# Final combine phase: residual additions of three late tiles moved from the Vector engine to GpSimd, with new semaphore counts and a later normalisation order

A Trainium2 kernel in raw Bass, reviewed for correctness before it was run.

## The reference

~~~python
import jax, jax.numpy as jnp
from jax import lax
import numpy as np
D_MODEL = 1024
BATCH = 1
SEQ = 1024
DEPTH = 1
DEC_BATCH = 1
DEC_SEQ = 32
PAST_LEN = 1024
CHUNK = 64
D_MIX = D_MODEL
RET_HEADS = 4
RET_DK = 128
RET_DV = 128
HG_HEADS = 4
HG_DK = 128
HG_DV = 128
RET_QK = RET_HEADS * RET_DK
RET_W = RET_HEADS * RET_DV
HG_QK = HG_HEADS * HG_DK
HG_W = HG_HEADS * HG_DV
IN_SIZES = (RET_QK, RET_QK, RET_W, RET_W, HG_QK, HG_QK, HG_W, HG_W)
D_IN = RET_QK * 2 + RET_W * 2 + HG_QK * 2 + HG_W * 2
N_GROUPS = 4
EXP_PER_GROUP = 4
N_EXPERTS = N_GROUPS * EXP_PER_GROUP
TOP_K = 2
D_EXPERT = 512
ROPE_BASE = 10000.0
EPS = 1e-6
kernel_name = "hymba_retention_hgrn2_hmoe_stream_step"
def rmsnorm(x, g):
    xf = x.astype(jnp.float32)
    y = xf * lax.rsqrt(jnp.mean(xf * xf, axis=-1, keepdims=True) + EPS)
    return (y * g.astype(jnp.float32)).astype(x.dtype)
def head_rmsnorm(o, g):
    H, dv = o.shape[2], o.shape[3]
    y = o * lax.rsqrt(jnp.mean(o * o, axis=-1, keepdims=True) + EPS)
    return y * g.astype(jnp.float32).reshape(H, dv)
def rotary(x, pos):
    half = x.shape[-1] // 2
    inv = 1.0 / (ROPE_BASE ** (jnp.arange(half, dtype=jnp.float32) / half))
    ang = pos.astype(jnp.float32)[:, None] * inv[None, :]
    cos = jnp.cos(ang)[None, :, None, :]
    sin = jnp.sin(ang)[None, :, None, :]
    x1 = x[..., :half].astype(jnp.float32)
    x2 = x[..., half:].astype(jnp.float32)
    return jnp.concatenate([x1 * cos - x2 * sin, x2 * cos + x1 * sin], axis=-1)
def retention_log_decay():
    return jnp.log(1.0 - jnp.exp2(-5.0 - jnp.arange(RET_HEADS, dtype=jnp.float32)))
def retention_chunk(S, q, k, v):
    L = q.shape[1]
    lg = retention_log_decay()
    j = jnp.arange(L, dtype=jnp.float32)
    diff = j[:, None] - j[None, :]
    D = jnp.where(diff[None] >= 0, jnp.exp(jnp.maximum(diff, 0.0)[None] * lg[:, None, None]), 0.0)
    A = jnp.einsum('blhk,bmhk->bhlm', q, k) * D[None]
    intra = jnp.einsum('bhlm,bmhv->blhv', A, v)
    inter_dec = jnp.exp((j[:, None] + 1.0) * lg[None, :])
    inter = jnp.einsum('blhk,bhkv->blhv', q, S) * inter_dec[None, :, :, None]
    k_dec = k * jnp.exp((L - 1.0 - j)[:, None] * lg[None, :])[None, :, :, None]
    S_new = jnp.exp(L * lg)[None, :, None, None] * S + jnp.einsum('blhk,blhv->bhkv', k_dec, v)
    return S_new, intra + inter
def hgrn2_chunk(S, q, k, v, logf):
    L = q.shape[1]
    b = jnp.cumsum(logf, axis=1)
    inter = jnp.einsum('blhk,bhkv->blhv', q * jnp.exp(b), S)
    causal = jnp.tril(jnp.ones((L, L), dtype=bool))
    diff = b[:, :, None] - b[:, None, :]
    dec = jnp.exp(jnp.where(causal[None, :, :, None, None], diff, -jnp.inf))
    A = jnp.einsum('blhk,bmhk,blmhk->bhlm', q, k, dec)
    intra = jnp.einsum('bhlm,bmhv->blhv', A, v)
    bl = b[:, -1]
    k_dec = k * jnp.exp(bl[:, None] - b)
    S_new = jnp.exp(bl)[..., None] * S + jnp.einsum('blhk,blhv->bhkv', k_dec, v)
    return S_new, intra + inter
def run_chunks(step, S0, seqs):
    T = seqs[0].shape[1]
    S0 = S0.astype(jnp.float32)
    if T <= CHUNK:
        return step(S0, *seqs)
    nc = T // CHUNK
    def to_chunks(a):
        return jnp.moveaxis(a.reshape((a.shape[0], nc, CHUNK) + a.shape[2:]), 1, 0)
    S, ys = lax.scan(lambda S, xs: step(S, *xs), S0, tuple(to_chunks(a) for a in seqs))
    ys = jnp.moveaxis(ys, 0, 1)
    return S, ys.reshape((ys.shape[0], T) + ys.shape[3:])
def split_cols(a, sizes):
    out, start = [], 0
    for s in sizes:
        out.append(a[..., start:start + s])
        start += s
    return out
def token_mixer(h, s_ret, s_hg, pos, W_in, ret_norm_g, hg_norm_g, lb, W_out):
    B, T, _ = h.shape
    proj = h @ W_in
    rq, rk, rv, rg, hq, hf, hi, hgt = split_cols(proj, IN_SIZES)
    q_r = rotary(rq.reshape(B, T, RET_HEADS, RET_DK), pos)
    k_r = rotary(rk.reshape(B, T, RET_HEADS, RET_DK), pos) * (RET_DK ** -0.5)
    v_r = rv.reshape(B, T, RET_HEADS, RET_DV)
    s_ret_new, o_r = run_chunks(retention_chunk, s_ret, (q_r, k_r, v_r))
    o_r = head_rmsnorm(o_r, ret_norm_g).reshape(B, T, RET_W) * jax.nn.silu(rg.astype(jnp.float32))
    z = hf.astype(jnp.float32)
    lb = lb.astype(jnp.float32)
    logf = jnp.log(lb + (1.0 - lb) * jax.nn.sigmoid(z)).reshape(B, T, HG_HEADS, HG_DK)
    k_h = ((1.0 - lb) * jax.nn.sigmoid(-z)).reshape(B, T, HG_HEADS, HG_DK)
    q_h = hq.reshape(B, T, HG_HEADS, HG_DK) * (HG_DK ** -0.5)
    v_h = hi.reshape(B, T, HG_HEADS, HG_DV)
    s_hg_new, o_h = run_chunks(hgrn2_chunk, s_hg, (q_h, k_h, v_h, logf))
    o_h = head_rmsnorm(o_h, hg_norm_g).reshape(B, T, HG_W) * jax.nn.silu(hgt.astype(jnp.float32))
    o = jnp.concatenate([o_r, o_h], axis=-1).astype(h.dtype)
    return o @ W_out, s_ret_new, s_hg_new
def hier_moe(h, W_rg, b_rg, W_re, b_re, W_gate_e, W_up_e, W_down_e):
    B, T, D = h.shape
    xt = h.reshape(B * T, D)
    pg = jax.nn.softmax((xt @ W_rg + b_rg).astype(jnp.float32), axis=-1)
    g_w, g_idx = lax.top_k(pg, 1)
    g_w, g_idx = g_w[:, 0], g_idx[:, 0]
    el = (xt @ W_re + b_re).astype(jnp.float32).reshape(-1, N_GROUPS, EXP_PER_GROUP)
    el_sel = jnp.einsum('ng,nge->ne', jax.nn.one_hot(g_idx, N_GROUPS, dtype=jnp.float32), el)
    pe = jax.nn.softmax(el_sel, axis=-1)
    e_w, e_loc = lax.top_k(pe, TOP_K)
    e_w = e_w / jnp.sum(e_w, axis=-1, keepdims=True)
    w = g_w[:, None] * e_w
    e_idx = g_idx[:, None] * EXP_PER_GROUP + e_loc
    combine = jnp.sum(jax.nn.one_hot(e_idx, N_EXPERTS, dtype=jnp.float32) * w[..., None], axis=1)
    combine = combine.astype(xt.dtype)
    y = jnp.zeros_like(xt)
    for e in range(N_EXPERTS):
        hid = jax.nn.silu(xt @ W_gate_e[e]) * (xt @ W_up_e[e])
        y = y + combine[:, e:e + 1] * (hid @ W_down_e[e])
    return y.reshape(B, T, D)
def trunk(x, c, s_ret, s_hg, pos, W_ada, b_ada, norm1_g, norm2_g, W_in, ret_norm_g, hgrn_norm_g,
          hgrn_lb_logits, W_out, W_router_group, b_router_group, W_router_expert, b_router_expert,
          W_gate_e, W_up_e, W_down_e, final_norm_g):
    lb_all = jnp.cumsum(jax.nn.softmax(hgrn_lb_logits.astype(jnp.float32), axis=0), axis=0)
    new_r, new_h = [], []
    for l in range(DEPTH):
        mod = jax.nn.silu(c) @ W_ada[l] + b_ada[l]
        sh1, sc1, gt1, sh2, sc2, gt2 = jnp.split(mod[:, None, :], 6, axis=-1)
        h = rmsnorm(x, norm1_g[l]) * (1 + sc1) + sh1
        mix, sr, shg = token_mixer(h, s_ret[l], s_hg[l], pos, W_in[l], ret_norm_g[l], hgrn_norm_g[l],
                                   lb_all[l], W_out[l])
        x = x + (gt1 * mix).astype(x.dtype)
        h = rmsnorm(x, norm2_g[l]) * (1 + sc2) + sh2
        ff = hier_moe(h, W_router_group[l], b_router_group[l], W_router_expert[l], b_router_expert[l],
                      W_gate_e[l], W_up_e[l], W_down_e[l])
        x = x + (gt2 * ff).astype(x.dtype)
        new_r.append(sr)
        new_h.append(shg)
    return rmsnorm(x, final_norm_g), jnp.stack(new_r), jnp.stack(new_h)
def setup_inputs(seed: int = 0) -> dict:
    key = jax.random.key(seed)
    ks = jax.random.split(key, 24)
    f32 = jnp.float32
    D = D_MODEL
    n = lambda k, shape, s: jax.random.normal(k, shape, f32) * s
    return {
        'x_prompt': n(ks[0], (BATCH, SEQ, D), 1.0),
        'x_sample': n(ks[1], (DEC_BATCH, DEC_SEQ, D), 1.0),
        'c_prompt': n(ks[2], (BATCH, D), 1.0),
        'c_sample': n(ks[3], (DEC_BATCH, D), 1.0),
        'state_ret': n(ks[4], (DEPTH, DEC_BATCH, RET_HEADS, RET_DK, RET_DV), 1.0),
        'state_hgrn': n(ks[5], (DEPTH, DEC_BATCH, HG_HEADS, HG_DK, HG_DV), 1.0),
        'W_ada': n(ks[6], (DEPTH, D, 6 * D), 0.5 * D ** -0.5),
        'b_ada': n(ks[7], (DEPTH, 6 * D), 0.02),
        'norm1_g': 1.0 + n(ks[8], (DEPTH, D), 0.02),
        'norm2_g': 1.0 + n(ks[9], (DEPTH, D), 0.02),
        'W_in': n(ks[10], (DEPTH, D, D_IN), D ** -0.5),
        'ret_norm_g': 1.0 + n(ks[11], (DEPTH, RET_W), 0.02),
        'hgrn_norm_g': 1.0 + n(ks[12], (DEPTH, HG_W), 0.02),
        'hgrn_lb_logits': n(ks[13], (DEPTH + 1, HG_QK), 0.5),
        'W_out': n(ks[14], (DEPTH, D_MIX, D), D_MIX ** -0.5),
        'W_router_group': n(ks[15], (DEPTH, D, N_GROUPS), D ** -0.5),
        'b_router_group': n(ks[16], (DEPTH, N_GROUPS), 0.01),
        'W_router_expert': n(ks[17], (DEPTH, D, N_EXPERTS), D ** -0.5),
        'b_router_expert': n(ks[18], (DEPTH, N_EXPERTS), 0.01),
        'W_gate_e': n(ks[19], (DEPTH, N_EXPERTS, D, D_EXPERT), D ** -0.5),
        'W_up_e': n(ks[20], (DEPTH, N_EXPERTS, D, D_EXPERT), D ** -0.5),
        'W_down_e': n(ks[21], (DEPTH, N_EXPERTS, D_EXPERT, D), D_EXPERT ** -0.5),
        'final_norm_g': 1.0 + n(ks[22], (D,), 0.02),
    }
def reference(x_prompt, x_sample, c_prompt, c_sample, state_ret, state_hgrn, W_ada, b_ada, norm1_g,
              norm2_g, W_in, ret_norm_g, hgrn_norm_g, hgrn_lb_logits, W_out, W_router_group,
              b_router_group, W_router_expert, b_router_expert, W_gate_e, W_up_e, W_down_e,
              final_norm_g):
    Bp, Tp, _ = x_prompt.shape
    Ts = x_sample.shape[1]
    s_ret0 = jnp.zeros((DEPTH, Bp, RET_HEADS, RET_DK, RET_DV), jnp.float32)
    s_hg0 = jnp.zeros((DEPTH, Bp, HG_HEADS, HG_DK, HG_DV), jnp.float32)
    pos_p = jnp.arange(Tp, dtype=jnp.int32)
    y_prompt, state_ret_prompt, state_hgrn_prompt = trunk(
        x_prompt, c_prompt, s_ret0, s_hg0, pos_p, W_ada, b_ada, norm1_g, norm2_g, W_in, ret_norm_g,
        hgrn_norm_g, hgrn_lb_logits, W_out, W_router_group, b_router_group, W_router_expert,
        b_router_expert, W_gate_e, W_up_e, W_down_e, final_norm_g)
    pos_s = PAST_LEN + jnp.arange(Ts, dtype=jnp.int32)
    y_sample, state_ret_sample, state_hgrn_sample = trunk(
        x_sample, c_sample, state_ret, state_hgrn, pos_s, W_ada, b_ada, norm1_g, norm2_g, W_in,
        ret_norm_g, hgrn_norm_g, hgrn_lb_logits, W_out, W_router_group, b_router_group,
        W_router_expert, b_router_expert, W_gate_e, W_up_e, W_down_e, final_norm_g)
    return (y_prompt, y_sample, state_ret_prompt, state_hgrn_prompt, state_ret_sample, state_hgrn_sample)
_drawn_inputs = setup_inputs
def setup_inputs(seed=0):
    import zlib
    import numpy as np
    out = dict(_drawn_inputs(seed))
    spreads = {}
    factors = {'norm1_g': 2.866,
     'norm2_g': 5.837,
     'ret_norm_g': 8.0,
     'hgrn_norm_g': 8.0,
     'b_router_group': 8.0,
     'b_router_expert': 27.949,
     'final_norm_g': 7.836}
    for name, (base, spread) in spreads.items():
        noise = np.random.default_rng([zlib.crc32(name.encode()), seed]).standard_normal(out[name].shape)
        drawn = base * np.exp(spread * noise) if base else spread * noise
        out[name] = __import__('jax').numpy.asarray(drawn.astype(out[name].dtype))
    for name, factor in factors.items():
        out[name] = (out[name] * factor).astype(out[name].dtype)
    return out
~~~

## The kernel before

This version passed the check below.

Parts that the change does not touch are left out, as marked.

~~~python
from contextlib import ExitStack
import numpy as np
import concourse.bass as bass
from concourse import mybir
F32 = mybir.dt.float32
F32R = mybir.dt.float32r
I32 = mybir.dt.int32
ALU = mybir.AluOpType
ACT = mybir.ActivationFunctionType
AX = mybir.AxisListType.X
P = 128
D = 1024
KD = D // P
SEQ = 1024
DEC = 32
PAST = 1024
NTOK = SEQ + DEC
NP_T = SEQ // P
NT = NP_T + 1
HEADS = 4
D_IN = 4096
EPS = 1e-6
N_GROUPS = 4
PER_GROUP = 4
NE = N_GROUPS * PER_GROUP
F = 512
KF = F // P
CHUNKS = 12
RAW = 6
EARLY = 0
SET_OF = (0, 1, 2, 3, 3, 3, 4, 4, 4)
GROUPS = ((0, 2), (2, 4), (4, 7), (7, NT))
W_OUT_AT = (4, 5, 0, 1, 2, 3, 4, 5)
UNIT_AT = (2560, 1536, 3584, 2048, 0, 512, 1024, 3072)
SLOTS = 2 * NTOK
ROWS = SLOTS + NT * P
PIECE = NTOK // 3
SCALE = float(np.float32(128.0) ** np.float32(-0.5))
LEVELS = (64, 32, 16, 8, 4, 2, 1)
SMALL = 5
REST = DEC
COLS = 1 + (NTOK - P) // REST
PRIMED = 4
KEPT = dict(ident=P, ones=P, tri=P, iota=NE, limits=COLS - 1, place=NE, token=NT)
TABLES = dict(cos=NT * 64, sin=NT * 64, ret_decay=HEADS * P, q_decay=HEADS * P, level_mask=(SMALL + 1) * 32, own_block=P,
              k_decay=2 * HEADS, s_decay=2 * HEADS)
CONSTS = {**KEPT, **TABLES}
N_KEPT, N_TABLES = sum(KEPT.values()), sum(TABLES.values())
AT = {name: at for part in (KEPT, TABLES) for name, at in zip(part, np.cumsum([0, *part.values()]).tolist())}
# ... lines 50 to 84 left out
def allocate(nc, ctx, phase):
    def sb(name, shape, dt=F32):
        return ctx.enter_context(nc.sbuf_tensor(f"{phase}_{name}", shape, dt))
    def ps(name, shape):
        return ctx.enter_context(nc.psum_tensor(f"{phase}_{name}", shape, F32))
    def sem(name):
        return ctx.enter_context(nc.semaphore(f"{phase}_{name}"))
# ... lines 92 to 96 left out
def phase_condition(nc, s):
    with ExitStack() as ctx:
        sb, ps, sem = allocate(nc, ctx, "condition")
        XB, LB = 5, 2
# ... lines 101 to 112 left out
        ps_ada = [ps(f"ps_ada{n}", [P, 512]) for n in range(2)]
        of_tile = lambda t: t.rearrange("p (k l) -> p k l", l=P)
        ps_x = [ps(f"ps_x{n}", [P, 4, P]) for n in range(2)] + [of_tile(t) for t in s.ps_p]
        bank = [s.ps_p[0], s.ps_p[1], s.ps_d.rearrange("p c l -> p (c l)")]
# ... lines 117 to 130 left out
        LUMPS = (0, 2, 1, 3)
        tile_at = lambda p: p - 1 if p else NT - 1
        rows_of = lambda p: xt[:, (p - 1) % XB, :] if p else x_dec[:, :]
        @block.sync
        def _(sp):
# ... lines 136 to 289 left out
        def _(dve):
# ... lines 291 to 335 left out
            def sample(g):
# ... lines 337 to 339 left out
                dve.wait_ge(xhigh, NT)
                part = s.h_sample[:, k:k + 4, :]
                dve.tensor_tensor(part, h32[:, k:k + 4, SEQ:NTOK], gain[:, k:k + 4, 1:2].broadcast_to([P, 4, DEC]),
                                  ALU.mult).then_inc(h_done, 1)
                dve.wait_ge(h_done, 4 * g + 1)
                dve.tensor_tensor(part, part, mod_col[:, k:k + 4, 1:2].broadcast_to([P, 4, DEC]), ALU.add)\
                   .then_inc(h_done, 1)
            def shifted(k):
# ... lines 348 to 385 left out
def phase_mixers(nc, s):
    R = HEADS
    with ExitStack() as ctx:
        sb, ps, sem = allocate(nc, ctx, "mixers")
        raw = s.raw.rearrange("p u (k n) -> p u k n", k=KD)
        w_hi, w_lo = s.w_hi, s.w_lo
        high_of = lambda u: s.w0_hi[:, :, :] if u in (0, 3) else w_hi[:, :, u % 4, :]
        low_of = lambda u: s.w0_lo[:, :, :] if u in (0, 3) else w_lo[:, :, u % 4, :]
        log_f = sb("log_f", [P, NTOK])
        hk = sb("hk", [P, NTOK])
# ... lines 396 to 462 left out
        pieces = [slice(n * PIECE, (n + 1) * PIECE) for n in range(3)]
        tile_at = lambda i: i - 1 if i else NT - 1
        at = lambda i: tile_at(i) * P
        frames = lambda i: width(tile_at(i))
        def counts(e, g):
            n = {m: e.snap(g * m + PRIMED) for m in (1, 2, 8, 9, 12, 16, 32, 36, 64, 80)}
# ... lines 469 to 471 left out
        def _(sp):
            w_in = a["W_in"][0].rearrange("(k p) n -> p k n", p=P)
            w_ada = a["W_ada"][0].rearrange("(k p) n -> p k n", p=P)
            def load(g, u):
# ... lines 476 to 499 left out
                if u == 4:
                    if not isinstance(g, int):
                        sp.wait_ge(ss_stored, sp.snap(g * 32 + PRIMED))
                        carry(sp, idle)
# ... lines 504 to 516 left out
            def sample_states(g):
                val = lambda v: v if isinstance(v, int) else sp.snap(v)
                head, made = val(g * 1), val(g * 9 + (1 + PRIMED))
                sp.wait_ge(s_done, made)
                if not isinstance(g, int):
                    carry(sp, idle)
                for c, name in enumerate(("ret", "hgrn")):
                    sp.dma_start(s.outs[f"state_{name}_sample"][0, 0, bass.ds(head, 1)].rearrange("h k v -> k h v"),
                                 s_sa[:, c:c + 1, :]).then_inc(ss_stored, 16)
            def late_stores(g):
                val = lambda v: v if isinstance(v, int) else sp.snap(v)
                head, after, added = val(g * 1), val(g * 9 + (9 + PRIMED)), val(g * 1 + (1 + PRIMED))
                sp.wait_ge(ada_read, added)
                if not isinstance(g, int):
                    carry(sp, idle)
                row = s.mod_scr.rearrange("s (r b q n) -> s r q b n", r=R, b=2, q=4)
# ... lines 533 to 535 left out
                sp.wait_ge(s_done, after)
                if not isinstance(g, int):
                    carry(sp, idle)
                for c, name in enumerate(("ret", "hgrn")):
                    sp.dma_start(s.outs[f"state_{name}_prompt"][0, 0, bass.ds(head, 1)].rearrange("h k v -> k h v"),
                                 s_pr[:, c:c + 1, :]).then_inc(sp_stored, 16)
                sp.wait_ge(out_done, after)
                if not isinstance(g, int):
                    carry(sp, idle)
                dst = s.o_scr.rearrange("(c g p) t -> g p c t", c=2, g=HEADS)
# ... lines 546 to 568 left out
        def _(pool):
# ... lines 570 to 575 left out
            with pool.Fori(0, R) as g:
                n = counts(pool, g)
                def refine(i):
                    w = frames(i)
                    b = i % 2
                    step = lambda m: n[36] + (4 * i + m)
                    m, y = mean_sq[0:w, b, :], norm[0:w, b, 0, :]
                    t = [norm[0:w, b, c, :] for c in range(4)]
# ... lines 584 to 612 left out
        def _(act):
            def split(u, raws, before):
                act.wait_ge(raw_in[u % 4], raws + 16 * (u // 4 + 1))
                if before is not None:
                    act.wait_ge(*before)
                act.activation(high_of(u), raw[:, u % 4], ACT.Copy).then_inc(hi_done, 1)
            with act.Fori(0, R) as g:
# ... lines 620 to 667 left out
                def squares_of(i):
# ... lines 669 to 679 left out
                    act.activation(mean_sq[0:w, b, :], mean_sq[0:w, b, :], ACT.Identity, bias=s.eps[0:w, :])\
                       .then_inc(seed_done, 1)
                def normalise(i):
                    w, b = frames(i), i % 2
                    act.wait_ge(norm_step, n[36] + 4 * (i + 1))
# ... lines 685 to 729 left out
                for i in range(NT + 2):
# ... lines 731 to 744 left out
                    if i >= 2:
                        normalise(i - 2)
                    if i >= 3:
                        store(i - 3)
# ... lines 749 to 762 left out
        def _(pe):
            def turned_piece(j, c, units, free):
                if c == 0:
                    pe.wait_ge(lo_done, units)
                if free is not None:
                    pe.wait_ge(*free)
                some_frames = pieces[c]
# ... lines 770 to 777 left out
            for g in range(R):
# ... lines 779 to 806 left out
                def scores(i):
# ... lines 808 to 817 left out
                    pe.wait_ge(ahc_done, n[8] + max(i - 1, 0))
                    block = lambda j: slice(32 * j, 32 * j + 32)
                    if w == P:
                        for j in range(2):
# ... lines 822 to 906 left out
        def _(dve):
# ... lines 908 to 911 left out
            with dve.Fori(0, R) as g:
                n = counts(dve, g)
                def split_next(u):
                    with dve.If(g < R - 1):
                        split(u, n[8] + 8)
                bound_at = lambda c: s.bound[:, c, bass.ds(n["round"], 1)]
                dve.wait_ge(kdec_done, n[9])
                col = dve.snap(g * 2 + AT["k_decay"])
# ... lines 920 to 1021 left out
                def rotary(i):
# ... lines 1023 to 1031 left out
                    if i:
                        dve.wait_ge(kdec_done, n[9] + i)
                    pair = lambda t, half: t[0:w].rearrange("p (c a) d -> p c a d", a=2)[:, :, half, :]
                    dve.tensor_tensor(rot[0:w, :, 0, :], pair(qk_cos, 0), pair(qk_sin, 1), ALU.subtract)
                    dve.tensor_tensor(rot[0:w, :, 1, :], pair(qk_cos, 1), pair(qk_sin, 0), ALU.add)\
# ... lines 1037 to 1067 left out
def phase_output(nc, s):
    with ExitStack() as ctx:
# ... lines 1070 to 1095 left out
        hi_done, lo_done, ohi_done, olo_done = sem("hi_done"), sem("lo_done"), sem("ohi_done"), sem("olo_done")
        gain_done, mm_done, gated, added, h_stored = (sem("gain_done"), sem("mm_done"), sem("gated"), sem("added"),
                                                      sem("h_stored"))
        root_done, rstd_step, scaled, h2_done = (sem("root_done"), sem("rstd_step"), sem("scaled"),
# ... lines 1100 to 1137 left out
        ident = s.const("ident")
        x_at = lambda i: s.x_mid[:, i, :] if i < NP_T else x_dec[:, :]
        @block.sync
        def _(sp):
# ... lines 1142 to 1147 left out
            def x_tile(i):
                if i >= 2:
                    sp.wait_ge(added, i - 1)
                src = a["x_prompt"][0, i * P:(i + 1) * P, :] if i < NP_T else a["x_sample"][0]
                sp.dma_start(x_old[0:width(i), i % 2, :], src).then_inc(x_in[i % 2], 16)
# ... lines 1153 to 1158 left out
            x_tile(0)
            mod_row = lambda q: s.mod_scr[q:q + 1, 0:3 * D].rearrange("o (c d) -> o c d", c=3)
            sp.dma_start(mod[0][:, 0:1], mod_row(0)[:, 0:1].broadcast_to([P, 1, D])).then_inc(x_in[0], 16)
            o_tile(2)
# ... lines 1163 to 1209 left out
        def _(act):
# ... lines 1211 to 1234 left out
            for i in range(NT):
# ... lines 1236 to 1238 left out
                if i:
                    turned(i - 1)
                act.wait_ge(added, i + 1)
                if i:
                    act.wait_ge(root_done, 3 * i)
                act.activation(squares[0:w, :], x_at(i), ACT.Square, scale=1.0 / 32.0,
                               accum_out=mean_sq[0:w, i:i + 1]).then_inc(root_done, 1)
                act.wait_ge(root_done, 3 * i + 1)
# ... lines 1247 to 1316 left out
        def _(dve):
# ... lines 1318 to 1349 left out
            def choose(group):
                lo, hi = GROUPS[group]
                N, T = hi - lo, slice(lo, hi)
# ... lines 1353 to 1355 left out
                of_group = one_g[:, 0:N].unsqueeze(3).broadcast_to([P, N, 4, 4])
                view = lambda t: t.rearrange("p t (g e) -> p t g e", g=4)
                x = view(by_expert[:, 0:N])
                then(dve.tensor_tensor(x, view(logits[:, T, 4:20]), of_group, ALU.mult))
# ... lines 1360 to 1386 left out
            def enter(group):
                lo, hi = GROUPS[group]
                N, T = hi - lo, slice(lo, hi)
# ... lines 1390 to 1425 left out
            for i in range(NT):
                w, b, q = width(i), i % 2, i // NP_T
                x_new = x_at(i)
                if 0 < i < NT - 1:
                    o_low(i + 1)
# ... lines 1431 to 1437 left out
                dve.wait_ge(x_in[b], arrived)
                dve.tensor_tensor(x_new, x_new, x_old[0:w, b, :], ALU.add).then_inc(added, 1)
                if i == 0:
                    norm_rows(0, P)
# ... lines 1442 to 1495 left out
def phase_experts(nc, s):
    CH = CHUNKS
    with ExitStack() as ctx:
        sb, ps, sem = allocate(nc, ctx, "experts")
        PAIRS = CH // 2
# ... lines 1501 to 1519 left out
        lists = sb("lists", [P, NE * COLS], I32)
        index = sb("index", [P, 1], I32)
        lists_in, index_done = sem("lists_in"), sem("index_done")
        hi_done, lo_done, used = sem("hi_done"), sem("lo_done"), sem("used")
# ... lines 1524 to 1565 left out
        def _(pool):
# ... lines 1567 to 1569 left out
            def gather(column, rows, n):
                pool.tensor_copy(index[0:rows, :], lists[0:rows, column]).then_inc(index_done, 1)
                pool.wait_ge(index_done, n)
                if not isinstance(n, int):
                    carry(pool, idle)
                pool.indirect_dma_start(out=x_rows[0:rows, :], out_offset=None, in_=s.h_scr[:, :],
                                        in_offset=bass.IndirectOffsetOnAxis(ap=index[0:rows, 0:1], axis=0))\
                    .then_inc(x_in, 16)
            def gather_rests(x, first):
# ... lines 1579 to 1612 left out
        def _(act):
# ... lines 1614 to 1658 left out
            def tile(x):
                last = isinstance(x, int)
                after = None if last else act.snap(x + 1)
                def pair(p):
                    if not last:
                        split(after, p)
                def silu(n):
# ... lines 1666 to 1678 left out
                with act.If(m > 0):
                    rest_out(x, end, m)
                if not last:
                    with act.If(m_next > 0):
                        rest_in(act.snap(end + 1))
# ... lines 1684 to 1686 left out
                pair(3)
                if not last:
                    rest_front(after, m_next, end)
                h_high(1)
                if not last:
                    x_high(after)
                pair(4)
# ... lines 1694 to 1718 left out
        def _(dve):
            def split(x, p):
                dve.wait_ge(hi_done, val(dve, x * PAIRS + (p + 1)))
                dve.tensor_tensor(w_lo[:, 2 * p:2 * p + 2], raw_pair[p], f32(w_hi[:, 2 * p:2 * p + 2]),
                                  ALU.subtract).then_inc(lo_done, 1)
            def x_low(x):
                for n in range(2):
                    dve.wait_ge(xhi_done, val(dve, x * 2 + (n + 1)))
                    last = dve.tensor_tensor(x_lo[:, 4 * n:4 * n + 4, :], ps_x[n][:, :, :],
                                             f32(x_hi[:, 4 * n:4 * n + 4, :]), ALU.subtract)
                last.then_inc(xlo_done, 1)
            def rest_product(x):
                m = plan(dve, val(dve, x + 32), COLS - 1)
                before = plan(dve, val(dve, x + 64), 2 * NTOK // REST)
                with dve.If(m > 0):
                    with dve.Fori(0, m) as j:
                        dve.wait_ge(rest_act, dve.snap((before + j) * 4 + (PRIMED + 2)))
                        carry(dve, idle)
                        dve.tensor_tensor(rest_hid[:, :], rest_hid[:, :], ps_r[:, P:2 * P], ALU.mult)\
                           .then_inc(rest_dve, 1)
            def tile(x):
                last = isinstance(x, int)
                after = None if last else dve.snap(x + 1)
                def pair(p):
                    if not last:
                        split(after, p)
                def product(n):
                    dve.wait_ge(act_done, val(dve, x * 4 + (2 * n + 1)))
                    dve.tensor_tensor(hid[:, n, :], hid[:, n, :], ps_g[n][:, 256:512], ALU.mult).then_inc(hid_done, 1)
                def h_low(n):
                    dve.wait_ge(act_done, val(dve, x * 4 + (2 * n + 2)))
                    dve.tensor_tensor(h_lo[:, 2 * n:2 * n + 2, :], ps_h[:, 2 * n:2 * n + 2, :],
                                      f32(h_hi[:, 2 * n:2 * n + 2, :]), ALU.subtract).then_inc(hid_done, 1)
                product(0)
                pair(0)
                h_low(0)
                pair(1)
                product(1)
                pair(2)
                if not last:
                    rest_product(after)
                h_low(1)
                if not last:
                    x_low(after)
                pair(3)
                pair(4)
                pair(5)
            for p in range(2):
                split(0, p)
            x_low(0)
            split(0, 2)
            rest_product(0)
            for p in range(3, PAIRS):
                split(0, p)
            experts(dve, tile)
        @block.tensor
        def _(pe):
            def turn_x(arrived, x):
                pe.wait_ge(x_in, arrived)
                if not isinstance(x, int):
                    pe.wait_ge(xlo_done, x)
                for k in range(KD):
                    last = pe.transpose(ps_x[k // 4][:, k % 4, :], x_rows[:, k * P:(k + 1) * P], ident)
                last.then_inc(xt_done, 1)
            def rest_in(x, r):
                pe.wait_ge(x_in, pe.snap(r * 16 + 16) if isinstance(x, int) else pe.snap((r + x) * 16))
                carry(pe, idle)
                out = ps_x[0].rearrange("p k t -> p (k t)")
                for k in range(KD):
                    last = pe.transpose(out[:, k * REST:(k + 1) * REST], x_rows[0:REST, k * P:(k + 1) * P],
                                        ident[0:REST, 0:REST])
                last.then_inc(rest_pe, 1)
            def rest_gate(x, r):
                pe.wait_ge(rest_act, pe.snap(r * 4 + 1))
                for p in range(4):
                    pe.wait_ge(raw_in[p], 64 if isinstance(x, int) else pe.snap(x * 64 + 64))
                carry(pe, idle)
                for k in range(KD):
                    for g in range(4):
                        w = raw[4 * (g // 2) + k // 2].rearrange("p (k m n) -> p k m n", k=2, m=2)
                        last = pe.matmul(ps_r[32 * g:32 * g + REST, 0:256].rearrange("p (m n) -> p m n", m=2),
                                         rest_x[:, k, :], w[:, k % 2, :, P * (g % 2):P * (g % 2) + P],
                                         start=(k == 0), stop=(k == KD - 1))
                last.then_inc(rest_pe, 1)
            def rest_turn(r):
                pe.wait_ge(rest_dve, r)
                carry(pe, idle)
                pe.transpose(ps_x[1][:, 0, :], rest_hid[:, :], ident).then_inc(rest_pe, 1)
            def rest_down(x, r):
                pe.wait_ge(rest_act, pe.snap(r * 4 + 3))
                for p in range(4, PAIRS):
                    pe.wait_ge(raw_in[p], 64 if isinstance(x, int) else pe.snap(x * 64 + 64))
                carry(pe, idle)
                for f in range(KF):
                    for g in range(4):
                        last = pe.matmul(ps_r[32 * g:32 * g + REST, 256:512], rest_h[:, 32 * f:32 * f + REST],
                                         raw[8 + f][:, 256 * g:256 * g + 256], start=(f == 0), stop=(f == KF - 1))
                last.then_inc(rest_pe, 1)
            def rest_front(x, m, before):
                with pe.If(m > 0):
                    rest_gate(x, pe.snap(before + 1))
                with pe.If(m > 1):
                    with pe.Fori(1, m) as j:
                        r = pe.snap(before + j)
                        rest_turn(r)
                        rest_down(x, r)
                        rest_in(x, pe.snap(r + 1))
                        rest_gate(x, pe.snap(r + 1))
            turn_x(16, 0)
            m = plan(pe, 32, COLS - 1)
            none = pe.snap(m * 0)
            with pe.If(m > 0):
                pe.wait_ge(xlo_done, 1)
                rest_in(0, pe.snap(none + 1))
            rest_front(0, m, none)
            def tile(x):
                last_expert = isinstance(x, int)
                h4 = val(pe, x * 4 + PRIMED)
                pair0 = val(pe, x * PAIRS)
                after = None if last_expert else pe.snap(x + 1)
                def turn_h(n):
                    pe.wait_ge(hid_done, val(pe, h4 + (2 * n + 1)))
                    for f in range(2):
                        ins = pe.transpose(ps_h[:, 2 * n + f, :], hid[:, n, f * P:(f + 1) * P], ident)
                    ins.then_inc(ht_done, 1)
                pe.wait_ge(xlo_done, val(pe, x + 1))
                pe.wait_ge(hid_done, h4)
                for half in range(2):
                    out = ps_g[half][:, :]
                    if half == 1:
                        m_next = None if last_expert else plan(pe, pe.snap(x + 33), COLS - 1)
                        with pe.If(m > 0):
                            rest_down(x, end)
                        if not last_expert:
                            with pe.If(m_next > 0):
                                rest_in(after, pe.snap(end + 1))
                    for k in range(KD):
                        c = 4 * half + k // 2
                        if k == 4:
                            if half == 1:
                                turn_h(0)
                            else:
                                m, end = rests(pe, x)
                                with pe.If(m > 0):
                                    rest_turn(end)
                        if k % 4 == 0:
                            pe.wait_ge(lo_done, val(pe, pair0 + (c // 2 + 1)))
                        at = slice(512 * (k % 2), 512 * (k % 2) + 512)
                        pe.matmul(out, x_hi[:, k, :], w_hi[:, c, at], start=(k == 0), stop=False)
                        pe.matmul(out, x_hi[:, k, :], w_lo[:, c, at], start=False, stop=False)
                        ins = pe.matmul(out, x_lo[:, k, :], w_hi[:, c, at], start=False, stop=(k == KD - 1))
                        if k % 2:
                            ins.then_inc(used, 1)
                if not last_expert:
                    rest_front(after, m_next, end)
                pe.wait_ge(y_done, val(pe, x + PRIMED))
                for f in range(KF):
                    if f == 1:
                        if not last_expert:
                            turn_x(pe.snap((end + m_next + x) * 16 + 32), after)
                        turn_h(1)
                    if f % 2 == 0:
                        pe.wait_ge(hid_done, val(pe, h4 + (f + 2)))
                        pe.wait_ge(lo_done, val(pe, pair0 + (5 + f // 2)))
                    for m_ in range(2):
                        at = slice(512 * m_, 512 * m_ + 512)
                        pe.matmul(ps_y[:, m_, :], h_hi[:, f, :], w_hi[:, 8 + f, at], start=(f == 0), stop=False)
                        pe.matmul(ps_y[:, m_, :], h_hi[:, f, :], w_lo[:, 8 + f, at], start=False, stop=False)
                        ins = pe.matmul(ps_y[:, m_, :], h_lo[:, f, :], w_hi[:, 8 + f, at], start=False,
                                        stop=(f == KF - 1))
                    ins.then_inc(used, 1)
            experts(pe, tile)
def phase_combine(nc, s):
    with ExitStack() as ctx:
        sb, ps, sem = allocate(nc, ctx, "combine")
        B, DIRECT = 3, 2
        late = sb("late", [P, NT - EARLY, 2, D])
        y = lambda i, c: s.slots[2 * i + c] if i < EARLY else late[0:width(i), i - EARLY, c]
        x_dec = sb("x_dec", [DEC, D])
        x_at = lambda i: s.x_mid[:, i] if i < NP_T else x_dec[:, :]
        part = sb("part", [P, B, D])
        gate_s = sb("gate_sample", [DEC, D])
        gate = lambda i: s.slots[2 * EARLY] if i < NP_T else gate_s[:, :]
        gain = s.slots[2 * EARLY + 1]
        squares = sb("squares", [P, D])
        mean_sq = sb("mean_sq", [P, NT])
        rstd = sb("rstd", [P, NT])
        share = sb("share", [P, NT, 2, P])
        ps_y = [ps(f"ps_y{n}", [P, 2, 512]) for n in range(B)]
        ident = s.const("ident")
        LANDED, STEPS = 64 * NE + 32, 3
        rows_in = sem("rows_in")
        first_done, added, root_done, out_done = (
            sem(n) for n in ("first_done", "added", "root_done", "out_done"))
        mixed = sem("mixed")
        stored = sem("stored")
        block = ctx.enter_context(nc.Block(no_gpsimd_drain=True))
        @block.sync
        def _(sp):
            sp.dma_start(gate_s[:, :], s.mod_scr[1:2, 3 * D:4 * D].broadcast_to([DEC, D])).then_inc(rows_in, 16)
            sp.dma_start(x_dec[:, :], s.x_scr).then_inc(rows_in, 16)
            for i in range(NT):
                w = width(i)
                sp.wait_ge(out_done, 2 * i + 2)
                dst = s.outs["y_prompt"][0, i * P:i * P + w, :] if i < NP_T else s.outs["y_sample"][0]
                sp.dma_start(dst, x_at(i)).then_inc(stored, 16)
            sp.wait_ge(stored, 16 * NT)
        @block.gpsimd
        def _(pool):
            for i in range(EARLY, NT):
                for c in range(2):
                    at = bass.IndirectOffsetOnAxis(ap=s.slot[0:width(i), c, i:i + 1], axis=0)
                    pool.indirect_dma_start(out=y(i, c), out_offset=None, in_=s.y_scr[0:SLOTS, :], in_offset=at)\
                        .then_inc(s.row_sets[SET_OF[i]], 16)
        def wait_rows(e, i):
            e.wait_ge(s.row_sets[SET_OF[i]], 32 * SET_OF.count(SET_OF[i]))
        @block.scalar
        def _(act):
            for i in range(DIRECT):
                wait_rows(act, i)
                act.activation(part[:, i], y(i, 0), ACT.Copy, scale=s.weight[:, 0, i:i + 1]).then_inc(first_done, 1)
                for t in range(DIRECT, NT) if i == 0 else ():
                    w = width(t)
                    for c in range(2):
                        last = act.activation(share[0:w, t, c, 0:w], ident[0:w, 0:w], ACT.Copy,
                                              scale=s.weight[0:w, c, t:t + 1])
                    last.then_inc(first_done, 1)
            for i in range(NT):
                w = width(i)
                act.wait_ge(added, STEPS * (i + 1))
                if i:
                    act.wait_ge(root_done, 2 * i)
                act.activation(squares[0:w, :], x_at(i), ACT.Square, scale=1.0 / 32.0,
                               accum_out=mean_sq[0:w, i:i + 1]).then_inc(root_done, 1)
                act.wait_ge(root_done, 2 * i + 1)
                act.activation(rstd[0:w, i:i + 1], mean_sq[0:w, i:i + 1], ACT.Sqrt, bias=s.eps[0:w, :])\
                   .then_inc(root_done, 1)
        @block.tensor
        def _(pe):
            for n, i in enumerate(range(DIRECT, NT)):
                w = width(i)
                pe.wait_ge(first_done, n + 2)
                wait_rows(pe, i)
                if n >= B:
                    pe.wait_ge(added, STEPS * (i - B) + 2)
                for m in range(2):
                    for c in range(2):
                        last = pe.matmul(ps_y[i % B][0:w, m, :], share[0:w, i, c, 0:w], y(i, c)[:, 512 * m:512 * m + 512],
                                         start=(c == 0), stop=(c == 1))
                last.then_inc(mixed, 1)
        @block.vector
        def _(dve):
            def normalise(i):
                w, b = width(i), i % B
                dve.wait_ge(root_done, 2 * i + 2)
                dve.reciprocal(rstd[0:w, i:i + 1], rstd[0:w, i:i + 1]).then_inc(out_done, 1)
                dve.wait_ge(out_done, 2 * i + 1)
                dve.scalar_tensor_tensor(out=x_at(i), in0=x_at(i), scalar=rstd[0:w, i:i + 1], in1=gain[0:w],
                                         op0=ALU.mult, op1=ALU.mult).then_inc(out_done, 1)
            dve.wait_ge(s.slot_in[EARLY], LANDED)
            for i in range(NT):
                w, b = width(i), i % B
                if i == NP_T:
                    dve.wait_ge(rows_in, 32)
                total = part[0:w, b]
                if i < DIRECT:
                    dve.wait_ge(first_done, 1 + i * (NT - DIRECT + 1))
                    dve.scalar_tensor_tensor(out=total, in0=y(i, 1), scalar=s.weight[0:w, 1, i:i + 1], in1=total,
                                             op0=ALU.mult, op1=ALU.add).then_inc(added, 1)
                    dve.wait_ge(added, STEPS * i + 1)
                else:
                    dve.wait_ge(mixed, i - DIRECT + 1)
                    dve.sem_inc(added, 1)
                    total = ps_y[b][0:w].rearrange("p m n -> p (m n)")
                dve.tensor_tensor(part[0:w, b], total, gate(i)[0:w], ALU.mult).then_inc(added, 1)
                dve.wait_ge(added, STEPS * i + STEPS - 1)
                dve.tensor_tensor(x_at(i), x_at(i), part[0:w, b], ALU.add).then_inc(added, 1)
                if i:
                    normalise(i - 1)
            normalise(NT - 1)
def build(nc, args, outs):
    s = Shared()
    s.args, s.outs = args, outs
    with ExitStack() as ctx:
        sb, ps, sem = allocate(nc, ctx, "all")
        s.consts = sb("consts_sb", [P, N_KEPT])
        s.eps = sb("eps", [P, 1])
        s.o_scr = nc.dram_tensor("o_scratch", [D, NTOK], F32).ap()
        s.mod_scr = nc.dram_tensor("mod_scratch", [2, 4 * D], F32).ap()
        s.h_scr = nc.dram_tensor("h_scratch", [NTOK, D], F32).ap()
        s.list_scr = nc.dram_tensor("list_scratch", [P * NE * COLS, 1], I32).ap()
        s.x_scr = nc.dram_tensor("x_scratch", [DEC, D], F32).ap()
        s.y_scr = nc.dram_tensor("y_scratch", [ROWS, D], F32).ap()
        s.slot = sb("slot", [P, 2, NT], I32)
        s.weight = sb("weight", [P, 2, NT])
        s.plan = sb("plan", [1, 96], I32)
        s.raw = sb("raw", [P, RAW, D])
        with ExitStack() as ctx2:
            sb2, ps2, _ = allocate(nc, ctx2, "early")
            s.tables = sb2("tables", [P, N_TABLES])
            s.cT = sb2("cT", [P, KD, 32])
            s.cols = sb2("cols", [P, 40])
            s.bound = sb2("bound", [P, 2, HEADS])
            s.h_hi = sb2("h_hi", [P, KD, NTOK], F32R)
            with nc.sbuf_tensor("early_h32", [P, KD, NTOK], F32) as s.h32:
                pass
            s.h_lo = sb2("h_lo", [P, KD, NTOK], F32R)
            s.h_sample = sb2("h_sample", [P, KD, DEC])
            s.w0_hi = sb2("w0_hi", [P, KD, P], F32R)
            s.w0_lo = sb2("w0_lo", [P, KD, P], F32R)
            s.w_hi = sb2("w_hi", [P, KD, 4, P], F32R)
            s.w_lo = sb2("w_lo", [P, KD, 4, P], F32R)
            s.ps_p = [ps2(f"ps_proj{n}", [P, 512]) for n in range(2)]
            s.ps_d = ps2("ps_d", [P, 4, P])
            phase_condition(nc, s)
            phase_mixers(nc, s)
        s.x_mid = sb("x_mid", [P, NP_T, D])
        with nc.sbuf_tensor("output_w_hi_in_more", [P, CHUNKS - RAW, D], F32R) as s.w_in_more:
            pass
        s.more = sb("raw_more", [P, CHUNKS - RAW, D])
        phase_output(nc, s)
        more = s.more
        part = lambda c, n: s.raw[:, c:c + n] if c < RAW else more[:, c - RAW:c - RAW + n]
        s.slots = [part(c, 1)[:, 0] for c in range(CHUNKS)]
        s.slot_pairs = [part(c, 2) for c in range(0, CHUNKS, 2)]
        s.slot_in = [sem(f"slot_in{n}") for n in range(CHUNKS // 2)]
        s.row_sets = [sem(f"row_set{n}") for n in range(SET_OF[-1] + 1)]
        phase_experts(nc, s)
        phase_combine(nc, s)
_INS = ["x_prompt", "x_sample", "c_prompt", "c_sample", "state_ret", "state_hgrn", "W_ada", "b_ada", "norm1_g",
        "norm2_g", "W_in", "ret_norm_g", "hgrn_norm_g", "hgrn_lb_logits", "W_out", "W_router_group",
        "b_router_group", "W_router_expert", "b_router_expert", "W_gate_e", "W_up_e", "W_down_e", "final_norm_g"]
_STATE = (1, 1, HEADS, P, P)
_OUTS = dict(y_prompt=(1, SEQ, D), y_sample=(1, DEC, D), state_ret_prompt=_STATE, state_hgrn_prompt=_STATE,
             state_ret_sample=_STATE, state_hgrn_sample=_STATE)
def kernel(**inputs):
    import concourse.bacc as _bacc
    from concourse.bass_utils import run_bass_kernel_spmd as _run
    nc = _bacc.Bacc("TRN2", target_bir_lowering=False, num_devices=1)
    arrays, args, outs = {}, {}, {}
    for name in [*_INS, "consts"]:
        a = np.ascontiguousarray(constants() if name == "consts" else inputs[name])
        arrays[f"in_{name}_dram"] = a
        args[name] = nc.dram_tensor(f"in_{name}_dram", a.shape, mybir.dt.from_np(a.dtype), kind="ExternalInput").ap()
    for name, shape in _OUTS.items():
        outs[name] = nc.dram_tensor(f"out_{name}_dram", shape, F32, kind="ExternalOutput").ap()
    build(nc, args, outs)
    r = _run(nc, [arrays], core_ids=[0])
    return tuple(r.results[0][f"out_{name}_dram"] for name in _OUTS)
~~~

## The change

The change takes work off the Vector engine at the tail of the combine phase. For tiles 5, 6 and 7 the residual addition `x + part` runs on GpSimd, which is idle once it has issued its gathers. A new semaphore `late_added` tells ScalarE, and the Vector engine's reuse of `part`, that those additions are finished. `sums(i)` replaces the fixed stride in `added`, since late tiles now contribute two increments instead of three. The normalisations of tiles 5 to 7 move behind the loop, ahead of tile 8's, so that none of them makes the Vector engine wait on GpSimd inside it.

~~~diff
--- before.py
+++ after.py
@@ -1906,12 +1906,14 @@
         share = sb("share", [P, NT, 2, P])
         ps_y = [ps(f"ps_y{n}", [P, 2, 512]) for n in range(B)]
         ident = s.const("ident")
         LANDED, STEPS = 64 * NE + 32, 3
+        LATE = (5, 6, 7)
+        sums = lambda i: sum(2 if t in LATE else STEPS for t in range(i))
         rows_in = sem("rows_in")
         first_done, added, root_done, out_done = (
             sem(n) for n in ("first_done", "added", "root_done", "out_done"))
-        mixed = sem("mixed")
+        mixed, late_added = sem("mixed"), sem("late_added")
         stored = sem("stored")
         block = ctx.enter_context(nc.Block(no_gpsimd_drain=True))
         @block.sync
         def _(sp):
@@ -1929,8 +1931,11 @@
                 for c in range(2):
                     at = bass.IndirectOffsetOnAxis(ap=s.slot[0:width(i), c, i:i + 1], axis=0)
                     pool.indirect_dma_start(out=y(i, c), out_offset=None, in_=s.y_scr[0:SLOTS, :], in_offset=at)\
                         .then_inc(s.row_sets[SET_OF[i]], 16)
+            for i in LATE:
+                pool.wait_ge(added, sums(i) + 2)
+                pool.tensor_tensor(x_at(i), x_at(i), part[:, i % B], ALU.add).then_inc(late_added, 1)
         def wait_rows(e, i):
             e.wait_ge(s.row_sets[SET_OF[i]], 32 * SET_OF.count(SET_OF[i]))
         @block.scalar
         def _(act):
@@ -1944,9 +1949,12 @@
                                               scale=s.weight[0:w, c, t:t + 1])
                     last.then_inc(first_done, 1)
             for i in range(NT):
                 w = width(i)
-                act.wait_ge(added, STEPS * (i + 1))
+                if i in LATE:
+                    act.wait_ge(late_added, LATE.index(i) + 1)
+                else:
+                    act.wait_ge(added, sums(i + 1))
                 if i:
                     act.wait_ge(root_done, 2 * i)
                 act.activation(squares[0:w, :], x_at(i), ACT.Square, scale=1.0 / 32.0,
                                accum_out=mean_sq[0:w, i:i + 1]).then_inc(root_done, 1)
@@ -1959,9 +1967,9 @@
                 w = width(i)
                 pe.wait_ge(first_done, n + 2)
                 wait_rows(pe, i)
                 if n >= B:
-                    pe.wait_ge(added, STEPS * (i - B) + 2)
+                    pe.wait_ge(added, sums(i - B) + 2)
                 for m in range(2):
                     for c in range(2):
                         last = pe.matmul(ps_y[i % B][0:w, m, :], share[0:w, i, c, 0:w], y(i, c)[:, 512 * m:512 * m + 512],
                                          start=(c == 0), stop=(c == 1))
@@ -1984,19 +1992,23 @@
                 if i < DIRECT:
                     dve.wait_ge(first_done, 1 + i * (NT - DIRECT + 1))
                     dve.scalar_tensor_tensor(out=total, in0=y(i, 1), scalar=s.weight[0:w, 1, i:i + 1], in1=total,
                                              op0=ALU.mult, op1=ALU.add).then_inc(added, 1)
-                    dve.wait_ge(added, STEPS * i + 1)
+                    dve.wait_ge(added, sums(i) + 1)
                 else:
                     dve.wait_ge(mixed, i - DIRECT + 1)
                     dve.sem_inc(added, 1)
                     total = ps_y[b][0:w].rearrange("p m n -> p (m n)")
+                if i - B in LATE:
+                    dve.wait_ge(late_added, LATE.index(i - B) + 1)
                 dve.tensor_tensor(part[0:w, b], total, gate(i)[0:w], ALU.mult).then_inc(added, 1)
-                dve.wait_ge(added, STEPS * i + STEPS - 1)
-                dve.tensor_tensor(x_at(i), x_at(i), part[0:w, b], ALU.add).then_inc(added, 1)
-                if i:
+                if i not in LATE:
+                    dve.wait_ge(added, sums(i) + 2)
+                    dve.tensor_tensor(x_at(i), x_at(i), part[0:w, b], ALU.add).then_inc(added, 1)
+                if 0 < i <= LATE[0]:
                     normalise(i - 1)
-            normalise(NT - 1)
+            for i in range(LATE[0], NT):
+                normalise(i)
 def build(nc, args, outs):
     s = Shared()
     s.args, s.outs = args, outs
     with ExitStack() as ctx:
~~~

## The check

The check is the build for the chip, then a run in the instruction-level simulator with its race detector on. The run must end, and the outputs must be finite and agree with the reference within bounds. The ways it can end:

A. it passes
B. a data race: two accesses to the same memory (SBUF, PSUM or DRAM) that nothing orders, a PSUM bank conflict among them
C. a semaphore race: a wait that different increments can meet, or an increment or clear that is not ordered with a wait and can change what the wait sees
D. deadlock or hang: instructions wait on each other for ever, whether the build finds the cycle, the simulator stops, or the run times out
E. NaN or inf turns up in an output or on the way
F. wrong values: finite, but they differ from the reference by more than the check allows
G. a read of memory that was never written or still holds another tile's data, or an access out of bounds
H. the build refuses the kernel: no space, an operand or instruction that the hardware rules do not allow, or a check of the builder such as low-precision accumulation
I. the chip stops the program with an error

## The review, before the run

**Counts.** `sums(0..9)` is 0, 3, 6, 9, 12, 15, 17, 19, 21, 24. The increments of `added` total 15 for tiles 0–4, 6 for tiles 5–7 and 3 for tile 8, which is 24. ScalarE's last wait, `sums(9)`, is reachable.

**x_mid, tiles 5–7.** GpSimd writes it and increments `late_added`. ScalarE waits `late_added` at 1, 2 and 3 before the square. `normalise(i)` waits `root_done`, and SP waits `out_done`. The chain is complete.

**part buffers.** Tile 8 reuses buffer 2 of tile 5, guarded by `late_added >= 1`. Tiles 5, 6 and 7 reuse the buffers of tiles 2, 3 and 4. Those additions are finished: for tile 5 because `normalise(3)`, run at i=4, depends on `added >= 12`, and for tiles 6 and 7 because `normalise(4)`, run at i=5, depends on `added >= 15`.

**PSUM.** `ps_y[i % B]` is rewritten after `sums(i - B) + 2`. Tiles 6, 7 and 8 wait for 11, 14 and 17, the multiplications of tiles 3, 4 and 5. GpSimd touches only SBUF.

**Deadlock.** Tile 8's wait for `late_added` needs only the multiplication of tile 5. The deferred normalisations hold back nothing that they need. No cycle found.

**Shapes and numerics.** The late tiles are full 128-row tiles, and the GpSimd operands are fp32 `[P, D]`. It is the same elementwise sum as before.

**Doubtful place: which increment reaches GpSimd's threshold.** For tiles from DIRECT on, the first step is `dve.sem_inc(added, 1)`, a bare semaphore operation. The second is the increment on completion of the multiplication. The Trainium skill's page "PSUM — Partial Sum Buffer" says semaphore operations run on the sequencer, which waits only for earlier instructions to be dispatched, not completed. A bare increment can therefore overtake a multiplication in flight.

Before the change this could not happen. Each trip waited for its multiplication. Before the next `sem_inc`, `normalise(i - 1)` issued a reciprocal behind the x addition and waited on `out_done` for it.

Now `if i not in LATE` removes the wait on the multiplication, and `if 0 < i <= LATE[0]` removes the normalisation for i = 6 and 7:

- i=5: the bare increment gives 16 and the multiplication 17. `normalise(4)` follows and waits for its reciprocal, queued behind that multiplication. GpSimd's wait for 17 is sound.
- i=6: the bare increment gives 18. The multiplication should give 19, but nothing waits for it.
- i=7: after `dve.wait_ge(mixed, 6)` the next bare increment fires. PE's tile 7 needs only `added >= 14`, so `mixed` does not depend on tile 6's multiplication. `added` can read 19 through this increment while that multiplication is still writing `part[:, 0]`.
- GpSimd waits `sums(6) + 2 = 19`. Two different increments can satisfy it, and one does not mean that the product is ready.
- i=8: the same. `sem_inc` precedes the `late_added` wait and can bring `added` to 21 with tile 7's multiplication outstanding. GpSimd's third wait is for 21.

The multiplication streams 1024 PSUM columns, so the window is not small. An early pass also makes GpSimd read `part[:, 0]` or `part[:, 1]` during the write, so a data race is the second face of the fault. The first cause is the ambiguous count. If the detector treated `sem_inc` as ordered behind earlier Vector completions, the version would pass.

Waiting on `added >= sums(i) + 2` for late tiles before the next `sem_inc`, or dropping the bare increment for them, would close it.

Least trust: `dve.sem_inc(added, 1)` at i=7 and i=8 against `pool.wait_ge(added, sums(i) + 2)`.

Chances: A 0.21, B 0.14, C 0.57, D 0.02, E 0.01, F 0.02, G 0.01, H 0.01, I 0.01.

Forecast: C

## The result

The version failed with a semaphore race.

~~~text
SemaphoreRace: DVE (I-10316) increments semaphore 249:combine_added from 19 to 20 and is not ordered after Pool (I-10144)'s wait for it >= 19, which can be met by DVE (I-10314) (incremented it to 19) and also by this update: on hardware the wait may pass after either.
~~~

## The repair

A later version passed the same check. Against the failing version:

~~~diff
--- before.py
+++ after.py
@@ -1902,23 +1902,23 @@
         gain = s.slots[2 * EARLY + 1]
         squares = sb("squares", [P, D])
         mean_sq = sb("mean_sq", [P, NT])
         rstd = sb("rstd", [P, NT])
         share = sb("share", [P, NT, 2, P])
         ps_y = [ps(f"ps_y{n}", [P, 2, 512]) for n in range(B)]
         ident = s.const("ident")
         LANDED, STEPS = 64 * NE + 32, 3
         LATE = (5, 6, 7)
-        sums = lambda i: sum(2 if t in LATE else STEPS for t in range(i))
+        sums = lambda i: sum(1 if t in LATE else STEPS for t in range(i))
         rows_in = sem("rows_in")
         first_done, added, root_done, out_done = (
             sem(n) for n in ("first_done", "added", "root_done", "out_done"))
-        mixed, late_added = sem("mixed"), sem("late_added")
+        mixed, late_gated, late_added = sem("mixed"), sem("late_gated"), sem("late_added")
         stored = sem("stored")
         block = ctx.enter_context(nc.Block(no_gpsimd_drain=True))
         @block.sync
         def _(sp):
             sp.dma_start(gate_s[:, :], s.mod_scr[1:2, 3 * D:4 * D].broadcast_to([DEC, D])).then_inc(rows_in, 16)
             sp.dma_start(x_dec[:, :], s.x_scr).then_inc(rows_in, 16)
             for i in range(NT):
                 w = width(i)
                 sp.wait_ge(out_done, 2 * i + 2)
@@ -1927,19 +1927,19 @@
             sp.wait_ge(stored, 16 * NT)
         @block.gpsimd
         def _(pool):
             for i in range(EARLY, NT):
                 for c in range(2):
                     at = bass.IndirectOffsetOnAxis(ap=s.slot[0:width(i), c, i:i + 1], axis=0)
                     pool.indirect_dma_start(out=y(i, c), out_offset=None, in_=s.y_scr[0:SLOTS, :], in_offset=at)\
                         .then_inc(s.row_sets[SET_OF[i]], 16)
             for i in LATE:
-                pool.wait_ge(added, sums(i) + 2)
+                pool.wait_ge(late_gated, LATE.index(i) + 1)
                 pool.tensor_tensor(x_at(i), x_at(i), part[:, i % B], ALU.add).then_inc(late_added, 1)
         def wait_rows(e, i):
             e.wait_ge(s.row_sets[SET_OF[i]], 32 * SET_OF.count(SET_OF[i]))
         @block.scalar
         def _(act):
             for i in range(DIRECT):
                 wait_rows(act, i)
                 act.activation(part[:, i], y(i, 0), ACT.Copy, scale=s.weight[:, 0, i:i + 1]).then_inc(first_done, 1)
                 for t in range(DIRECT, NT) if i == 0 else ():
@@ -1962,19 +1962,22 @@
                 act.activation(rstd[0:w, i:i + 1], mean_sq[0:w, i:i + 1], ACT.Sqrt, bias=s.eps[0:w, :])\
                    .then_inc(root_done, 1)
         @block.tensor
         def _(pe):
             for n, i in enumerate(range(DIRECT, NT)):
                 w = width(i)
                 pe.wait_ge(first_done, n + 2)
                 wait_rows(pe, i)
                 if n >= B:
-                    pe.wait_ge(added, sums(i - B) + 2)
+                    if i - B in LATE:
+                        pe.wait_ge(late_gated, LATE.index(i - B) + 1)
+                    else:
+                        pe.wait_ge(added, sums(i - B) + 2)
                 for m in range(2):
                     for c in range(2):
                         last = pe.matmul(ps_y[i % B][0:w, m, :], share[0:w, i, c, 0:w], y(i, c)[:, 512 * m:512 * m + 512],
                                          start=(c == 0), stop=(c == 1))
                 last.then_inc(mixed, 1)
         @block.vector
         def _(dve):
             def normalise(i):
                 w, b = width(i), i % B
@@ -1994,19 +1997,20 @@
                     dve.scalar_tensor_tensor(out=total, in0=y(i, 1), scalar=s.weight[0:w, 1, i:i + 1], in1=total,
                                              op0=ALU.mult, op1=ALU.add).then_inc(added, 1)
                     dve.wait_ge(added, sums(i) + 1)
                 else:
                     dve.wait_ge(mixed, i - DIRECT + 1)
                     dve.sem_inc(added, 1)
                     total = ps_y[b][0:w].rearrange("p m n -> p (m n)")
                 if i - B in LATE:
                     dve.wait_ge(late_added, LATE.index(i - B) + 1)
-                dve.tensor_tensor(part[0:w, b], total, gate(i)[0:w], ALU.mult).then_inc(added, 1)
+                dve.tensor_tensor(part[0:w, b], total, gate(i)[0:w], ALU.mult)\
+                   .then_inc(late_gated if i in LATE else added, 1)
                 if i not in LATE:
                     dve.wait_ge(added, sums(i) + 2)
                     dve.tensor_tensor(x_at(i), x_at(i), part[0:w, b], ALU.add).then_inc(added, 1)
                 if 0 < i <= LATE[0]:
                     normalise(i - 1)
             for i in range(LATE[0], NT):
                 normalise(i)
 def build(nc, args, outs):
     s = Shared()
~~~

## Which parts matter

Each of these was run through the same check:

- only the part of the repair at lines 1911 to 1911 (from `sums = lambda i: sum(2 if t in LATE else STEPS for t in range(i))`) of the failing version: failed with a data race ("RaceCondition: Single-core race (core 0) / READ(combine_part) without proper synchronization with prior op WRITE(combine_part) which is DVE instruction #1341, but this READ is only synchronized with DVE instructions through #1339. / Prior Instruction I-10314 : DVE TensorTensor out=[dt.float32@combine_part_set:[[3072, 128], [1, 1024]]] in=[dt.float32@combine_ps_y0_set:[[1024, 128], [1, 1024]], dt.float32@all_raw_set:[[6144, 128], [1, 1024]]] op=AluOpType.mult  update:S[combine_added]++1")
- only the part of the repair at lines 1915 to 1915 (from `mixed, late_added = sem("mixed"), sem("late_added")`) of the failing version: failed with a semaphore race, as before
- the repair without its part at lines 1911 to 1911 (from `sums = lambda i: sum(2 if t in LATE else STEPS for t in range(i))`) of the failing version: deadlocked ("DeadlockException: Deadlock detected! / simulate(): machine quiescent with 14 timeline(s) still parked — deadlock: /   core 0 I-10077: parked on SemWait { wait: SyncWait { sync_type: semaphore, id: 251, ant_name: Some("combine_out_done"), wait_mode: sem_ge_imm, wait_value: Some(12), wait_reg: None }, receive_overhead_ns: 0 }")
- the repair without its part at lines 1936 to 1936 (from `pool.wait_ge(added, sums(i) + 2)`) of the failing version: failed with a data race ("RaceCondition: Single-core race (core 0) / READ(combine_part) without proper synchronization with prior op WRITE(combine_part) which is DVE instruction #1341, but this READ is only synchronized with DVE instructions through #1339. / Prior Instruction I-10314 : DVE TensorTensor out=[dt.float32@combine_part_set:[[3072, 128], [1, 1024]]] in=[dt.float32@combine_ps_y0_set:[[1024, 128], [1, 1024]], dt.float32@all_raw_set:[[6144, 128], [1, 1024]]] op=AluOpType.mult  update:S[combine_late_gated]++1")
- the repair without its part at lines 1971 to 1971 (from `pe.wait_ge(added, sums(i - B) + 2)`) of the failing version: passed the check
- the repair without its part at lines 2003 to 2003 (from `dve.tensor_tensor(part[0:w, b], total, gate(i)[0:w], ALU.mult).then_in`) of the failing version: deadlocked ("DeadlockException: Deadlock detected! / simulate(): machine quiescent with 24 timeline(s) still parked — deadlock: /   core 0 I-10077: parked on SemWait { wait: SyncWait { sync_type: semaphore, id: 251, ant_name: Some("combine_out_done"), wait_mode: sem_ge_imm, wait_value: Some(12), wait_reg: None }, receive_overhead_ns: 0 }")

## Why

**The fault.** In the late trips the semaphore `added` has two kinds of increment. `dve.sem_inc(added, 1)` is a bare semaphore operation, and the multiplication into `part` raises `added` when it completes. GpSimd's new wait, `pool.wait_ge(added, sums(i) + 2)`, is meant to be met by the multiplication, but it only counts.

After tile 4, `added` stands at 15. The intended order is:

- trip 5: bare increment 16, multiplication 17
- trip 6: bare increment 18, multiplication 19
- trip 7: bare increment 20, multiplication 21

By this count the tool's wait for `>= 19` is GpSimd's wait for tile 6, since `sums(6) + 2` is 19. I-10314 is tile 6's multiplication, which a later race message prints as a `mult` reading `combine_ps_y0`. I-10316 is the bare increment of trip 7, 19 to 20.

In trip 6, `if i not in LATE` skips the Vector engine's own wait on the multiplication. `if 0 < i <= LATE[0]` skips `normalise`, whose `out_done` wait for the reciprocal held the next trip back. Only `dve.wait_ge(mixed, i - DIRECT + 1)` stands before trip 7's bare increment. PE's tile 7 needs only `added >= 14`, so `mixed` does not imply that tile 6's multiplication has finished. The bare increment can therefore bring `added` from 18 to 19, which is the ambiguity the tool reports.

By the same count, GpSimd's wait for 21 is open to trip 8's bare increment. The tool stopped before saying so.

**The repair.** Late multiplications now raise `late_gated`, and GpSimd waits `late_gated >= LATE.index(i) + 1`. Nothing else raises that semaphore, and its three increments come from completions on one in-order engine. This is a cure: each value means one more finished product.

The runs separate the parts:

- Line 1936 (GpSimd's wait) is essential. Without it GpSimd waits for 18 in the new numbering. Trip 7's bare increment supplies that, and the run fails with a data race between GpSimd's read of `part` and I-10314. The detector thus does not order a bare increment behind an earlier Vector completion that the Vector engine has not waited for.
- Line 2003 (the increment) is essential. Without it `late_gated` never rises, and the run deadlocks.
- Line 1911 must follow from the move. Late tiles now add only one to `added`. With the old `sums`, tile 8's `dve.wait_ge(added, sums(i) + 2)` wants 23, while only 20 can have arrived. That wait stands in the loop ahead of the deferred normalisations, so `out_done` stops at 10. The waiter printed is I-10077, for 12, which is SP's wait for tile 5.
- Line 1911 alone makes GpSimd wait for 18 for tile 6. Tile 6's own bare increment meets that, hence the data race.
- Line 1915 only declares the semaphore. Alone it changes nothing.
- Line 1971 is not needed. Without it PE's tile 8 waits for `added >= 17`, which is trip 6's bare increment. That follows `normalise(4)`, which waits for a reciprocal issued behind tile 5's multiplication. The run passed.

**Not settled.** No run tests lines 1936 and 2003 with both 1911 and 1971 left out. No run tests the simpler alternative of letting the Vector engine wait for each late multiplication before the next trip (not run).

## On a chip

It could do harm. The Trainium skill's page "PSUM — Partial Sum Buffer" says that semaphore operations run on the sequencer, which waits only for the dispatch of earlier engine instructions. GpSimd could then add a partly written `part` into tile 6 or 7 and give wrong rows of `y_prompt`; no run on a chip is shown.

## The review in hindsight

The review forecast C and named the wait the tool reported. The deciding step was following what stood between one trip's multiplication and the next trip's `dve.sem_inc(added, 1)`. It found the two conditions that removed both waits, and counted 19 as reachable through the bare increment. It left open whether the detector orders a bare increment behind earlier Vector completions. The repair without line 1936 answers that it does not.

One proposed remedy is wrong. "dropping the bare increment for them" would leave tile 8's bare increment, since tile 8 is not late. With one increment per late tile, tile 7's product would be the increment to 18. Trip 8's bare increment could supply 18 while that multiplication is in flight, so GpSimd's wait for tile 7 would stay ambiguous (not run). The review checked trips 7 and 8 in the failing code but did not recount them for this remedy. The other remedy, a Vector wait on each late multiplication, restores the ordering that the earlier version had; it was not run.

## What to carry to other kernels

When a change removes a wait from a loop, list every increment that the wait kept apart, bare semaphore operations included, and test each remaining threshold against the next trip's increments. A bare increment issued after an engine instruction does not say that the instruction has finished, unless a wait that covers the instruction, or an explicit drain, stands between the two. Give a new consumer on another engine a semaphore raised only by the completions it needs. Then recompute every threshold on the old semaphore, because a stale count can deadlock or let a wait pass early.
